# Re-spacing the gate projection across the first attention's steps, with the waits and PSUM tile order around it

A Trainium2 kernel in raw Bass, reviewed for correctness before it was run.

## The reference

~~~python
import jax, jax.numpy as jnp
from jax import lax
import numpy as np
D_MODEL = 1024
BATCH = 1
SEQ = 512
DEPTH = 1
CHUNK = 64
LEFT_CHUNKS = 8
BAND = (LEFT_CHUNKS + 1) * CHUNK
N_HEADS = 8
HEAD_DIM = 64
D_ATTN = N_HEADS * HEAD_DIM
D_CONV = 512
CONV_K = 31
MAX_REL = 128
D_FF = 2816
FFN_CONV_K = 3
EPS = 1e-6
NEG_INF = -1e30
IN_WIDTHS = (D_ATTN, D_ATTN, D_ATTN, D_CONV, D_CONV, D_MODEL, D_MODEL)
D_IN = D_ATTN * 3 + D_CONV * 2 + D_MODEL * 2
def rms_norm(x, g):
    xf = x.astype(jnp.float32)
    y = xf * lax.rsqrt(jnp.mean(xf * xf, axis=-1, keepdims=True) + EPS)
    return (y * g.astype(jnp.float32)).astype(x.dtype)
def layer_norm(x, g, b):
    xf = x.astype(jnp.float32)
    mu = jnp.mean(xf, axis=-1, keepdims=True)
    var = jnp.mean(jnp.square(xf - mu), axis=-1, keepdims=True)
    y = (xf - mu) * lax.rsqrt(var + EPS)
    return (y * g.astype(jnp.float32) + b.astype(jnp.float32)).astype(x.dtype)
def causal_dwconv(x, w, b):
    k = w.shape[0]
    y = lax.conv_general_dilated(
        x, w[:, None, :].astype(x.dtype), window_strides=(1,), padding=[(k - 1, 0)],
        dimension_numbers=('NWC', 'WIO', 'NWC'), feature_group_count=x.shape[-1])
    return y + b
def chunk_band(t):
    b, s, h, dh = t.shape
    nc = s // CHUNK
    tc = t.reshape(b, nc, CHUNK, h, dh)
    tp = jnp.pad(tc, ((0, 0), (LEFT_CHUNKS, 0), (0, 0), (0, 0), (0, 0)))
    band = jnp.stack([tp[:, j:j + nc] for j in range(LEFT_CHUNKS + 1)], axis=2)
    return band.reshape(b, nc, BAND, h, dh)
def chunked_rel_attention(q, k, v, rel_bias):
    b, s, _ = q.shape
    nc = s // CHUNK
    qc = q.reshape(b, nc, CHUNK, N_HEADS, HEAD_DIM)
    kb = chunk_band(k.reshape(b, s, N_HEADS, HEAD_DIM))
    vb = chunk_band(v.reshape(b, s, N_HEADS, HEAD_DIM))
    scores = jnp.einsum('bcqhd,bckhd->bhcqk', qc, kb).astype(jnp.float32) * (HEAD_DIM ** -0.5)
    qi = jnp.arange(CHUNK)
    kj = jnp.arange(BAND)
    rel = LEFT_CHUNKS * CHUNK + qi[:, None] - kj[None, :]
    idx = jnp.clip(rel, -MAX_REL, MAX_REL) + MAX_REL
    bias = rel_bias[:, idx].astype(jnp.float32)
    scores = scores + bias[None, :, None, :, :]
    key_chunk = jnp.arange(nc)[:, None] - LEFT_CHUNKS + (kj // CHUNK)[None, :]
    valid = key_chunk >= 0
    scores = jnp.where(valid[None, None, :, None, :], scores, NEG_INF)
    probs = jax.nn.softmax(scores, axis=-1).astype(v.dtype)
    out = jnp.einsum('bhcqk,bckhd->bcqhd', probs, vb)
    return out.reshape(b, s, D_ATTN)
def token_mixer(h, w_in, b_in, rel_bias, w_attn_o, w_dw, b_dw, g_ln, b_ln,
                w_conv_o, b_conv_o, w_mix_o):
    z = h @ w_in + b_in
    splits = list(np.cumsum(IN_WIDTHS)[:-1])
    q, k, v, glu_a, glu_b, gate_a, gate_b = jnp.split(z, splits, axis=-1)
    a = chunked_rel_attention(q, k, v, rel_bias) @ w_attn_o
    u = glu_a * jax.nn.sigmoid(glu_b)
    u = causal_dwconv(u, w_dw, b_dw)
    u = jax.nn.silu(layer_norm(u, g_ln, b_ln))
    cb = u @ w_conv_o + b_conv_o
    y = jax.nn.sigmoid(gate_a) * a + jax.nn.sigmoid(gate_b) * cb
    return y @ w_mix_o
def conv_ffn(h, w_up, w_dw, b_dw, w_down):
    u = causal_dwconv(h @ w_up, w_dw, b_dw)
    val, gt = jnp.split(u, 2, axis=-1)
    return (jax.nn.gelu(gt) * val) @ w_down
def first_inputs(seed: int = 0) -> dict:
    key = jax.random.key(seed)
    ks = jax.random.split(key, 26)
    L = DEPTH
    def nrm(k, shape, scale):
        return jax.random.normal(k, shape, jnp.float32) * scale
    def gain(k, shape):
        return 1.0 + 0.1 * jax.random.normal(k, shape, jnp.float32)
    return {
        "x": nrm(ks[0], (BATCH, SEQ, D_MODEL), 1.0),
        "c": nrm(ks[1], (BATCH, D_MODEL), 1.0),
        "w_ada": nrm(ks[2], (L, D_MODEL, 6 * D_MODEL), 0.5 * D_MODEL ** -0.5),
        "b_ada": nrm(ks[3], (L, 6 * D_MODEL), 0.01),
        "g_pre_mix": gain(ks[4], (L, D_MODEL)),
        "g_post_mix": gain(ks[5], (L, D_MODEL)),
        "w_in": nrm(ks[6], (L, D_MODEL, D_IN), D_MODEL ** -0.5),
        "b_in": nrm(ks[7], (L, D_IN), 0.01),
        "rel_bias": nrm(ks[8], (L, N_HEADS, 2 * MAX_REL + 1), 0.5),
        "w_attn_o": nrm(ks[9], (L, D_ATTN, D_MODEL), D_ATTN ** -0.5),
        "w_dw_conv": nrm(ks[10], (L, CONV_K, D_CONV), CONV_K ** -0.5),
        "b_dw_conv": nrm(ks[11], (L, D_CONV), 0.01),
        "g_conv_ln": gain(ks[12], (L, D_CONV)),
        "b_conv_ln": nrm(ks[13], (L, D_CONV), 0.01),
        "w_conv_o": nrm(ks[14], (L, D_CONV, D_MODEL), D_CONV ** -0.5),
        "b_conv_o": nrm(ks[15], (L, D_MODEL), 0.01),
        "w_mix_o": nrm(ks[16], (L, D_MODEL, D_MODEL), D_MODEL ** -0.5),
        "g_pre_ffn": gain(ks[17], (L, D_MODEL)),
        "g_post_ffn": gain(ks[18], (L, D_MODEL)),
        "w_up": nrm(ks[19], (L, D_MODEL, 2 * D_FF), D_MODEL ** -0.5),
        "w_dw_ffn": nrm(ks[20], (L, FFN_CONV_K, 2 * D_FF), FFN_CONV_K ** -0.5),
        "b_dw_ffn": nrm(ks[21], (L, 2 * D_FF), 0.01),
        "w_down": nrm(ks[22], (L, D_FF, D_MODEL), D_FF ** -0.5),
    }
def first_block(x, c, w_ada, b_ada, g_pre_mix, g_post_mix, w_in, b_in, rel_bias,
              w_attn_o, w_dw_conv, b_dw_conv, g_conv_ln, b_conv_ln, w_conv_o,
              b_conv_o, w_mix_o, g_pre_ffn, g_post_ffn, w_up, w_dw_ffn, b_dw_ffn,
              w_down):
    c_act = jax.nn.silu(c)
    for l in range(DEPTH):
        mod = c_act @ w_ada[l] + b_ada[l]
        sh_m, sc_m, gt_m, sh_f, sc_f, gt_f = [m[:, None, :] for m in jnp.split(mod, 6, axis=-1)]
        h = rms_norm(x, g_pre_mix[l]) * (1.0 + sc_m) + sh_m
        y = token_mixer(h, w_in[l], b_in[l], rel_bias[l], w_attn_o[l], w_dw_conv[l],
                        b_dw_conv[l], g_conv_ln[l], b_conv_ln[l], w_conv_o[l],
                        b_conv_o[l], w_mix_o[l])
        x = x + gt_m * rms_norm(y, g_post_mix[l])
        h = rms_norm(x, g_pre_ffn[l]) * (1.0 + sc_f) + sh_f
        y = conv_ffn(h, w_up[l], w_dw_ffn[l], b_dw_ffn[l], w_down[l])
        x = x + gt_f * rms_norm(y, g_post_ffn[l])
    return x
DEPTH_2 = 2
N_MIXERS = 2
PLE_DIM = 256
NEG_BIG = -1e30
A_HEADS = 16
A_KV_HEADS = 4
A_GROUP = A_HEADS // A_KV_HEADS
A_HEAD_DIM = D_MODEL // A_HEADS
A_WIDTH = A_HEADS * A_HEAD_DIM
A_KV_WIDTH = A_KV_HEADS * A_HEAD_DIM
A_IN = A_WIDTH + 2 * A_KV_WIDTH + A_WIDTH
WINDOW = 128
BLOCK = 128
B_HEADS = 16
B_NOPE = 64
B_ROPE = 32
B_VDIM = 64
B_WIDTH = B_HEADS * B_VDIM
Q_LORA = 384
KV_LORA = 256
B_IN = Q_LORA + KV_LORA + B_ROPE + B_WIDTH
ROPE_THETA = 10000.0
Q_BLOCK = 128
N_A = (DEPTH_2 + 1) // 2
N_B = DEPTH_2 // 2
def rms_norm_2(x, g):
    xf = x.astype(jnp.float32)
    y = xf * lax.rsqrt(jnp.mean(xf * xf, axis=-1, keepdims=True) + EPS)
    return (y * g.astype(jnp.float32)).astype(x.dtype)
def alibi_slopes(n):
    return 2.0 ** (-8.0 * jnp.arange(1, n + 1, dtype=jnp.float32) / n)
def rotate(x, cos, sin):
    half = x.shape[-1] // 2
    x1, x2 = x[..., :half], x[..., half:]
    return jnp.concatenate([x1 * cos - x2 * sin, x1 * sin + x2 * cos], axis=-1)
def windowed_gqa(u, w_in, sink, w_out):
    B_, S, _ = u.shape
    nb = S // BLOCK
    proj = u @ w_in
    q, k, v, z = jnp.split(proj, [A_WIDTH, A_WIDTH + A_KV_WIDTH, A_WIDTH + 2 * A_KV_WIDTH], axis=-1)
    q = q.reshape(B_, nb, BLOCK, A_KV_HEADS, A_GROUP, A_HEAD_DIM).swapaxes(0, 1)
    k = k.reshape(B_, S, A_KV_HEADS, A_HEAD_DIM)
    v = v.reshape(B_, S, A_KV_HEADS, A_HEAD_DIM)
    pad = ((0, 0), (BLOCK, BLOCK), (0, 0), (0, 0))
    kp = jnp.pad(k, pad)
    vp = jnp.pad(v, pad)
    scale = A_HEAD_DIM ** -0.5
    slopes = alibi_slopes(A_HEADS).reshape(A_KV_HEADS, A_GROUP)
    sink_l = sink.astype(jnp.float32).reshape(A_KV_HEADS, A_GROUP)
    qi = jnp.arange(BLOCK)
    kj = jnp.arange(3 * BLOCK)
    rel = (kj[None, :] - BLOCK) - qi[:, None]
    dist = jnp.abs(rel).astype(jnp.float32)
    in_window = jnp.abs(rel) <= WINDOW
    def block_fn(args):
        q_blk, b = args
        start = b * BLOCK
        k_blk = lax.dynamic_slice_in_dim(kp, start, 3 * BLOCK, axis=1)
        v_blk = lax.dynamic_slice_in_dim(vp, start, 3 * BLOCK, axis=1)
        s_pos = start - BLOCK + kj
        valid = in_window & ((s_pos >= 0) & (s_pos < S))[None, :]
        logits = jnp.einsum('bqkgd,bskd->bkgqs', q_blk, k_blk).astype(jnp.float32) * scale
        logits = logits - slopes[:, :, None, None] * dist
        logits = jnp.where(valid, logits, NEG_BIG)
        sink_col = jnp.broadcast_to(sink_l[None, :, :, None, None], logits.shape[:-1] + (1,))
        probs = jax.nn.softmax(jnp.concatenate([logits, sink_col], axis=-1), axis=-1)[..., :-1]
        return jnp.einsum('bkgqs,bskd->bqkgd', probs.astype(v_blk.dtype), v_blk)
    o = lax.map(block_fn, (q, jnp.arange(nb)))
    o = o.swapaxes(0, 1).reshape(B_, S, A_WIDTH)
    return (o * jax.nn.silu(z)) @ w_out
def mla(u, w_in, q_norm, w_qb, kv_norm, w_kvb, w_out):
    B_, S, _ = u.shape
    nb = S // Q_BLOCK
    proj = u @ w_in
    cq, ckv, k_rope, z = jnp.split(proj, [Q_LORA, Q_LORA + KV_LORA, Q_LORA + KV_LORA + B_ROPE], axis=-1)
    q = (rms_norm_2(cq, q_norm) @ w_qb).reshape(B_, S, B_HEADS, B_NOPE + B_ROPE)
    q_nope, q_rope = q[..., :B_NOPE], q[..., B_NOPE:]
    kv = (rms_norm_2(ckv, kv_norm) @ w_kvb).reshape(B_, S, B_HEADS, B_NOPE + B_VDIM)
    k_nope, v = kv[..., :B_NOPE], kv[..., B_NOPE:]
    half = B_ROPE // 2
    inv_freq = ROPE_THETA ** (-jnp.arange(half, dtype=jnp.float32) / half)
    ang = jnp.arange(S, dtype=jnp.float32)[:, None] * inv_freq[None, :]
    cos, sin = jnp.cos(ang).astype(u.dtype), jnp.sin(ang).astype(u.dtype)
    q_rope = rotate(q_rope, cos[:, None, :], sin[:, None, :])
    k_rope = rotate(k_rope, cos, sin)
    scale = (B_NOPE + B_ROPE) ** -0.5
    qn = q_nope.reshape(B_, nb, Q_BLOCK, B_HEADS, B_NOPE).swapaxes(0, 1)
    qr = q_rope.reshape(B_, nb, Q_BLOCK, B_HEADS, B_ROPE).swapaxes(0, 1)
    def block_fn(args):
        qn_b, qr_b = args
        logits = (jnp.einsum('bqhd,bshd->bhqs', qn_b, k_nope)
                  + jnp.einsum('bqhr,bsr->bhqs', qr_b, k_rope)).astype(jnp.float32) * scale
        probs = jax.nn.softmax(logits, axis=-1)
        return jnp.einsum('bhqs,bshd->bqhd', probs.astype(v.dtype), v)
    o = lax.map(block_fn, (qn, qr)).swapaxes(0, 1).reshape(B_, S, B_WIDTH)
    return (o * jax.nn.silu(z)) @ w_out
def second_inputs(seed: int = 0) -> dict:
    key = jax.random.key(seed)
    ks = jax.random.split(key, 18)
    f32 = jnp.float32
    nrm = lambda k, shape, s: jax.random.normal(k, shape, f32) * s
    gain = lambda k, shape: 1.0 + 0.05 * jax.random.normal(k, shape, f32)
    return {
        "x": jax.random.normal(ks[0], (BATCH, SEQ, D_MODEL), f32),
        "p": jax.random.normal(ks[1], (DEPTH_2, BATCH, SEQ, PLE_DIM), f32),
        "norm_g": gain(ks[2], (DEPTH_2, D_MODEL)),
        "a_w_in": nrm(ks[3], (N_A, D_MODEL, A_IN), D_MODEL ** -0.5),
        "a_sink": nrm(ks[4], (N_A, A_HEADS), 1.0),
        "a_w_out": nrm(ks[5], (N_A, A_WIDTH, D_MODEL), A_WIDTH ** -0.5),
        "b_w_in": nrm(ks[6], (N_B, D_MODEL, B_IN), D_MODEL ** -0.5),
        "b_q_norm": gain(ks[7], (N_B, Q_LORA)),
        "b_w_qb": nrm(ks[8], (N_B, Q_LORA, B_HEADS * (B_NOPE + B_ROPE)), Q_LORA ** -0.5),
        "b_kv_norm": gain(ks[9], (N_B, KV_LORA)),
        "b_w_kvb": nrm(ks[10], (N_B, KV_LORA, B_HEADS * (B_NOPE + B_VDIM)), KV_LORA ** -0.5),
        "b_w_out": nrm(ks[11], (N_B, B_WIDTH, D_MODEL), B_WIDTH ** -0.5),
        "ple_w": nrm(ks[12], (DEPTH_2, PLE_DIM, D_MODEL), PLE_DIM ** -0.5),
        "ple_norm_g": gain(ks[13], (DEPTH_2, D_MODEL)),
        "ple_w_gate": nrm(ks[14], (DEPTH_2, D_MODEL, D_MODEL), D_MODEL ** -0.5),
        "final_norm_g": gain(ks[15], (D_MODEL,)),
    }
def second_block(x, p, norm_g, a_w_in, a_sink, a_w_out, b_w_in, b_q_norm, b_w_qb,
              b_kv_norm, b_w_kvb, b_w_out, ple_w, ple_norm_g, ple_w_gate, final_norm_g):
    h = x
    for i in range(DEPTH_2):
        u = rms_norm_2(h, norm_g[i])
        j = i // N_MIXERS
        if i % N_MIXERS == 0:
            y = windowed_gqa(u, a_w_in[j], a_sink[j], a_w_out[j])
        else:
            y = mla(u, b_w_in[j], b_q_norm[j], b_w_qb[j], b_kv_norm[j], b_w_kvb[j], b_w_out[j])
        h = h + y
        gate = jax.nn.sigmoid(rms_norm_2(h, ple_norm_g[i]) @ ple_w_gate[i])
        h = h + (p[i] @ ple_w[i]) * gate
    return rms_norm_2(h, final_norm_g)
def setup_inputs(seed=0):
    out = dict(first_inputs(seed))
    for name, value in second_inputs(seed + 1).items():
        if name != "x":
            out[name + "_2"] = value
    return out
def reference(
    x, c, w_ada, b_ada, g_pre_mix, g_post_mix, w_in, b_in, rel_bias, w_attn_o, w_dw_conv,
    b_dw_conv, g_conv_ln, b_conv_ln, w_conv_o, b_conv_o, w_mix_o, g_pre_ffn, g_post_ffn, w_up,
    w_dw_ffn, b_dw_ffn, w_down, p_2, norm_g_2, a_w_in_2, a_sink_2, a_w_out_2, b_w_in_2,
    b_q_norm_2, b_w_qb_2, b_kv_norm_2, b_w_kvb_2, b_w_out_2, ple_w_2, ple_norm_g_2,
    ple_w_gate_2, final_norm_g_2,
):
    x = first_block(
        x, c, w_ada, b_ada, g_pre_mix, g_post_mix, w_in, b_in, rel_bias, w_attn_o, w_dw_conv,
        b_dw_conv, g_conv_ln, b_conv_ln, w_conv_o, b_conv_o, w_mix_o, g_pre_ffn, g_post_ffn,
        w_up, w_dw_ffn, b_dw_ffn, w_down,
    )
    return second_block(
        x, p_2, norm_g_2, a_w_in_2, a_sink_2, a_w_out_2, b_w_in_2, b_q_norm_2, b_w_qb_2,
        b_kv_norm_2, b_w_kvb_2, b_w_out_2, ple_w_2, ple_norm_g_2, ple_w_gate_2, final_norm_g_2,
    )
_drawn_inputs = setup_inputs
def setup_inputs(seed=0):
    import zlib
    import numpy as np
    out = dict(_drawn_inputs(seed))
    spreads = {}
    factors = {'b_ada': 3.992,
     'b_in': 8.0,
     'b_dw_conv': 8.0,
     'b_conv_ln': 8.0,
     'b_conv_o': 8.0,
     'b_dw_ffn': 8.0,
     'norm_g_2': 4.574,
     'a_sink_2': 64.0,
     'b_q_norm_2': 8.0,
     'b_kv_norm_2': 8.0,
     'ple_norm_g_2': 13.875}
    for name, (base, spread) in spreads.items():
        noise = np.random.default_rng([zlib.crc32(name.encode()), seed]).standard_normal(out[name].shape)
        drawn = base * np.exp(spread * noise) if base else spread * noise
        out[name] = __import__('jax').numpy.asarray(drawn.astype(out[name].dtype))
    for name, factor in factors.items():
        out[name] = (out[name] * factor).astype(out[name].dtype)
    return out
~~~

## The kernel before

This version passed the check below.

Parts that the change does not touch are left out, as marked.

~~~python
from contextlib import ExitStack
import numpy as np
import concourse.bass as bass
from concourse import mybir
F32 = mybir.dt.float32
F32R = mybir.dt.float32r
ALU = mybir.AluOpType
ACT = mybir.ActivationFunctionType
AX = mybir.AxisListType
P = 128
TOK = 512
D = 1024
KT = D // P
NT = TOK // P
EPS = 1e-6
H1 = 8
HD = 64
D_ATTN = H1 * HD
D_CONV = 512
CONV_K = 31
PAD = CONV_K - 1
CT = D_CONV // P
CHUNK = 64
MAX_REL = 128
D_FF = 2816
FT = D_FF // P
FFN_K = 3
A_HEADS, A_KV, A_GROUP = 16, 4, 4
WINDOW = 128
B_HEADS, B_NOPE, B_ROPE, B_V = 16, 64, 32, 64
Q_LORA, KV_LORA = 384, 256
QT, KVT = Q_LORA // P, KV_LORA // P
PLE = 256
PT_K = PLE // P
MASKED = -1e30
LOWEST = -3e38
CHW = KT * P
RAW = 2
SLOTS = 4
WEIGHT_LEAD = 3
LIN = 4
S_BANK, T_BANK = 4, 6
MOD_BANK, STAT_BANK = 6, 7
S2_BANK, S3_BANK = 4, 5
STAGES = [("ple", 4), ("glu", 8), ("qk", 8), ("v", 4), ("gates", 2 * KT), ("ac", KT), ("mix", KT), ("up", 2 * FT), ("down", FT),
# ... lines 46 to 48 left out
CH = {}
N_CHUNKS = 0
for _name, _n in STAGES:
    CH[_name] = N_CHUNKS
    N_CHUNKS += _n
VECS = [("c", KT), ("b_ada", 6 * KT), ("g_pre_mix", KT), ("g_post_mix", KT), ("b_in", 36), ("w_dw", CONV_K * CT),
        ("b_dw", CT), ("g_ln", CT), ("b_ln", CT), ("b_conv_o", KT), ("g_pre_ffn", KT), ("g_post_ffn", KT),
        ("w_dwf", FFN_K * 2 * FT), ("b_dwf", 2 * FT), ("norm_a", KT), ("norm_b", KT), ("q_norm", QT),
        ("kv_norm", KVT), ("ple_g0", KT), ("ple_g1", KT), ("final_g", KT)]
VO = {}
N_VECS = 0
for _name, _n in VECS:
    VO[_name] = N_VECS
    N_VECS += _n
BI_Q, BI_K, BI_V, BI_GA, BI_GB, BI_A, BI_B = 0, 4, 8, 12, 16, 20, 28
SQ = {}
_n = 0
for _name, _count in (("pre_mix", KT), ("conv", CT), ("mix", KT), ("down", KT), ("norm_a", KT), ("a_out", KT),
                      ("a_gate", KT), ("lora", QT + KVT), ("b_out", KT), ("b_gate", KT)):
    SQ[_name] = _n
    _n += _count
ADA_LATE = [2, 4, 3, 5]
def head_order():
    order = []
    for pair in range(A_KV // 2):
        for j in range(A_GROUP):
            order += [2 * pair * A_GROUP + j, (2 * pair + 1) * A_GROUP + j]
    return order
LN_SUM, LN_SUB, LN_SQUARE, LN_SCALE, LN_OUT = 17, 18, 20, 25, 28
ADA_FIRST = 2
TAP_LAG = 10
def tap_sequence():
    order = []
    for k in range(CONV_K + TAP_LAG):
        order += [(f, k) for f in range(2) if k < CONV_K] + ([(2, k - TAP_LAG)] if k >= TAP_LAG else [])
    return order
GLU_TAPS, QK_TAPS, V_TAPS = 10, 3, 5
FIRST_TAPS = 2 * GLU_TAPS + 8 * QK_TAPS + 4 * V_TAPS
def mixer_blocks(i):
    return [divmod(4 * i + b, KT) for b in range(4)] if i < NT * H1 else []
def mixer_tiles():
    order = []
    for i in range(NT * H1 + NT + 1):
        h, t = divmod(i, NT)
        if t == 0 and 2 <= h <= H1 + 1:
            order.append(("o", h - 2))
        order += [("g", f) for f, k in mixer_blocks(i) if k == KT - 1]
        if i == LN_SUM:
            order.append(("mean", 0))
        if i == LN_SQUARE + 3:
            order.append(("var", 0))
        if i % 8 == 3 and i >= 11:
            order.append(("l", i // 8 - 1))
    return order
def gate_piece(i):
    return divmod(i, KT) if 0 <= i < KT * (KT - 1) else None
def banded_tiles():
    order = []
    for i in range(NT * A_HEADS + NT + 1):
        h, t = divmod(i, NT)
        if t == 0 and 2 <= h <= A_HEADS + 1:
            order.append(("o", h - 2))
        if gate_piece(i) is not None and gate_piece(i)[1] == KT - 1:
            order.append(("z", gate_piece(i)[0] + 1))
    return order
def mla_pieces(h, t):
    pieces = []
    if h % 2 == 0 and t >= 1:
        pieces.append(("q", h + 2, t - 1, t))
    if h % 2 == 1 and t <= 1:
        pieces.append(("k", h + 1, t, t + 1))
    if h % 2 == 1 and t >= 2:
        pieces.append(("q", h + 2, t - 2, t - 1))
    if h % 2 == 0 and t == 0:
        pieces.append(("q", h + 1, QT - 1, QT))
    pieces = [p for p in pieces if p[1] < B_HEADS and not (h == 0 and t == 0)]
    if t >= 1 and 1 <= h <= B_HEADS:
        pieces.append(("o", h - 1, t - 1, t))
    if t == 0 and h >= 2:
        pieces.append(("o", h - 2, 3, 4))
    if t == 0 and h >= 3 and h % 2 == 1:
        pieces.append(("l", h // 2 - 1, 0, 1))
    return pieces
def mla_tiles():
    order = [("k", 0), ("q", 0)] + [("v", t) for t in range(2 * NT)] + [("q", 1)]
    for i in range(NT * B_HEADS + NT + 1):
        for kind, h, _, end in mla_pieces(*divmod(i, NT)):
            if end == {"k": KVT, "q": QT, "o": 4, "l": 1}[kind]:
                order.append((kind, h))
    return order
def build(nc, t_x, t_w, t_ada, t_vecs, t_ident, t_rope, t_rope_k, t_rel, t_alibi, t_sink, t_p, out, pl_store):
    with ExitStack() as ctx:
        def sb(name, shape, dt=F32):
            return ctx.enter_context(nc.sbuf_tensor(name, shape, dt))
        def sem(name):
            return ctx.enter_context(nc.semaphore(name))
# ... lines 145 to 184 left out
        ada_g = at("ada_g0", 96, [P, D]), at("ada_g1", 100, [P, D])
        acc_g = at("acc_g", 104, [P, D])
        acc_a = at("acc_a", 96, [P, 2, D])
        p_raw = at("p_raw", 48, [P, 2 * PT_K, TOK])
# ... lines 189 to 234 left out
        ps = ctx.enter_context(nc.psum_tensor("ps", [P, 8, TOK], F32))
# ... lines 236 to 261 left out
        R = h_ready
# ... lines 263 to 270 left out
        LT = {}
# ... lines 272 to 293 left out
        n_up = len(evicted)
        tmps_a = tmps_ahead + H1 // 2 + 2 * KT + FT
        LT["a_q"] = plan(KT, tmp_w, tmps_a)
        LT["a_k"] = plan(2, R["k_a"])
# ... lines 298 to 317 left out
        class Attn:
# ... lines 319 to 323 left out
            def step(self, i):
                pair, s = divmod(i, 2 * NT)
                return 2 * pair + s % 2, s // 2
            def turned(self, i):
# ... lines 328 to 333 left out
        causal = [(0, t + 1) for t in range(NT)]
        band = [(max(t - 1, 0), min(t + 2, NT)) for t in range(NT)]
        full = [(0, NT)] * NT
        n1 = NT * H1
        n2 = n1 + NT * A_HEADS
        attn1 = Attn(H1, 0, lambda h: (qk_hi[half(h), h // 2, :], qk_lo[half(h), h // 2, :]),
                     lambda h: (qk_hi[half(h), 4 + h // 2, :], qk_lo[half(h), 4 + h // 2, :]),
                     lambda h, s: (v_hi[:, s, P * (h // 2):P * (h // 2) + P], v_lo[:, s, P * (h // 2):P * (h // 2) + P]),
# ... lines 342 to 347 left out
        attn3 = Attn(B_HEADS, n2, lambda h: (q3_hi[0:96, h % 2, :], q3_lo[0:96, h % 2, :]),
                     lambda h: (k3_hi[0:96, h % 2, :], k3_lo[0:96, h % 2, :]),
                     lambda h, s: (vb_hi[:, s, P * (h // 2):P * (h // 2) + P], vb_lo[:, s, P * (h // 2):P * (h // 2) + P]),
                     p3, (pt3_hi, pt3_lo), full, lambda h: tile3["o", h], [[(s, 0, 2) for s in range(4)], [(s, 2, 4) for s in range(4)]],
                     lambda pair: tile3["l", pair], lambda pair: sq[:, pair % 2, :], H1 // 2)
        used_at = {}
        def chunks_of(name, tiles):
# ... lines 355 to 357 left out
        for f in range(2 * KT):
            used_at[CH["gates"] + f] = (lin_done, tile1["g", f] + 1)
        for name in ("glu", "qk", "mix", "up", "a_q", "a_k", "a_out", "a_gate", "b_c", "b_z", "b_out", "b_gate"):
            chunks_of(name, 1)
# ... lines 362 to 399 left out
        def _(pool):
# ... lines 401 to 432 left out
            for u in range(2 * KT):
                group, k = divmod(u, KT)
                acc = (acc_g, acc_p)[group]
                pool.wait_ge(ada_g_prod, u + 1)
                if k:
# ... lines 438 to 454 left out
            for u in range(16):
                if u == 0:
                    pool.wait_ge(lin_done, tile1["o", H1 - 1] + 1)
                if u == 3:
                    pool.wait_ge(mod_sum, 4)
# ... lines 460 to 531 left out
        def _(pe):
# ... lines 533 to 584 left out
                squares[0] += 1
            def added_squares(name):
                q = squares[0]
                assert q == SQ[name]
                begin_event()
                pe.wait_ge(sq_used, q + KT - 2)
                pe.matmul(ps[:, STAT_BANK, :], ones[:, :], sq[:, 0, :], start=True, stop=False).then_inc(sq_used, 1)
                pe.wait_ge(sq_ready, q + KT)
                pe.matmul(ps[:, STAT_BANK, :], ones[:, :], sq[:, 1, :], start=False, stop=True).then_inc(sq_used, 1)
                squares[0] += KT
            def mod_group(g, acc):
                pe.wait_ge(*((ada_g_used, (KT - 1) * (g - 1)) if g in (2, 3) else (ada_used, KT * (g + 1 if g < 2 else g - 1))))
                if g:
                    pe.wait_ge(mod_ready, g)
                for j in range(KT):
                    m = pe.matmul(ps[:, MOD_BANK, j:j + 1], acc[:, P * j:P * j + P], ones[:, 0:1], start=True, stop=True)
                m.then_inc(mod_sum, 1)
            def pair_scores(a, i):
                n = a.n0 + i
                if n:
                    pe.wait_ge(m_ready, n)
                h, t = a.step(i)
                b, e = a.spans[t]
                q = [cols(a.q(h + j), P * t) for j in range(2)]
                k = [cols(a.k(h + j), P * b, P * (e - b)) for j in range(2)]
                for part, (w, r) in enumerate(((0, 0), (0, 1), (1, 0))):
                    for j in range(2):
                        m = pe.matmul(ps[:, S_BANK + j, 0:P * (e - b)], q[j][w], k[j][r], start=(part == 0), stop=(part == 2))
                        if part == 2:
                            m.then_inc(s_done, 1)
            def half_values(a, i):
                pe.wait_ge(pt_ready, a.n0 + i + 1)
                (h, t), j = a.step(i), i % 2
                tile = a.lin(h // 2 * 2 + t // 2)
                if j == 0:
                    free_bank(tile)
                o = ps[:, tile % LIN, 2 * P * j:2 * P * j + 2 * P]
                keys = a.over_keys[t // 2]
                for c, (s, t0, t1) in enumerate(keys):
                    r = tuple(pt[:, s, 2 * P * j + P * t0:2 * P * j + P * t1] for pt in a.pt)
                    m = mm3(o[:, P * t0:P * t1], a.v(h, s), r, c == 0, c == len(keys) - 1, skip=True)
                m.then_inc(lin_done if j else v_half, 1)
            def turn(a, i):
                n = a.n0 + i
                if a is attn3:
                    pe.wait_ge(s_free, n - n2 + 1)
                elif a is attn1:
                    pe.wait_ge(e_done, n + 1)
                else:
                    pe.wait_ge(p_ready_act if i % 2 else p_ready, i // 2 + 1)
                if n >= 2:
                    pe.wait_ge(pt_ready, n - 1)
                b, e = a.spans[i % NT if a is attn3 else a.step(i)[1]]
                for s in range(b, e):
                    m = pe.transpose(ps[:, T_BANK + n % 2, P * s:P * s + P], a.p[:, n % 4, a.p_at + P * (s - b):a.p_at + P * (s - b) + P], ident[:, :])
                m.then_inc(t_done, 1)
            def inverses(a, pair):
                o = free_bank(a.inv(pair))
                pe.wait_ge(l_rows, a.pairs_ahead + pair + 1)
                for t in range(NT):
                    m = pe.transpose(o[:, P * t:P * t + P], a.spread(pair)[:, P * t:P * t + P], ident[:, :])
                m.then_inc(lin_done, 1)
            def pair_attention(a, after, between=None):
                pe.wait_ge(stat_free, events[0])
                for i in range(a.steps + NT + 1):
                    if i < a.steps and i % 2 == 0:
                        pair_scores(a, i)
                    if between is not None:
                        between(i)
# ... lines 654 to 657 left out
                    after(i)
                    if a is attn1 and i % 8 == 3 and i >= 11:
                        inverses(a, i // 8 - 1)
            def scores3(h, t):
# ... lines 662 to 668 left out
                if keys_half != 1:
                    pe.wait_ge(pt_ready, n2 + NT * h + 2 * (part + 1))
                    if part == 0:
                        free_bank(attn3.lin(h))
                o = ps[:, attn3.lin(h) % LIN, :]
                for i, (s, t0, t1) in enumerate(attn3.over_keys[part]):
                    if i // 2 == keys_half:
                        r = tuple(pt[:, s, P * t0:P * t1] for pt in attn3.pt)
                        m = mm3(o[:, P * t0:P * t1], attn3.v(h, s), r, i == 0, i == NT - 1, skip=True)
                if keys_half != 0:
                    m.then_inc((v_half, lin_done)[part], 1)
            def attention3(before, after):
                pe.wait_ge(stat_free, events[0])
                for i in range(attn3.steps + NT + 1):
                    h, t = divmod(i, NT)
                    if h < B_HEADS:
                        if t == 0:
                            before(h)
                        scores3(h, t)
                    if 0 <= i - 3 < attn3.steps:
                        turn(attn3, i - 3)
                    after(h, t)
            A, B = (a_hi, a_lo), (b_hi, b_lo)
            tiles("ple", KT, (p_hi, p_lo), R["p"], kt=PT_K, per=4)
            pe.wait_ge(ones_set, 1)
            for k in range(KT):
                square_sum(k, KT)
            tiles("ple", KT, (p_hi[:, PT_K:2 * PT_K, :], p_lo[:, PT_K:2 * PT_K, :]), R["p"], PT_K, kt=PT_K, per=4, first=KT)
            mod_group(0, acc_a[:, 0, :])
            mod_group(1, acc_a[:, 1, :])
            tiles("glu", 8, A, R["h1"])
            tiles("qk", 8, A)
            token_tiles(LT["v"], CH["v"], 4, A, D_ATTN, KT)
            pe.wait_ge(R["qk"], 8)
            pe.wait_ge(R["v"], NT)
            pe.wait_ge(conv_step, FIRST_TAPS)
            def gate_blocks(blocks):
                for f, k in blocks:
                    o = ps[:, tile1["g", f] % LIN, :]
                    if k == 0:
                        free_bank(tile1["g", f])
                    m = mm3(o, cols(weights(CH["gates"] + f), P * k), (a_hi[:, k, :], a_lo[:, k, :]), k == 0, k == KT - 1, skip=True)
                    if k == KT - 1:
                        m.then_inc(lin_done, 1)
            def conv_mean():
                o = free_bank(tile1["mean", 0])
                pe.wait_ge(conv_step, CONV_K * (CT - 1))
                pe.wait_ge(conv_step_p, CONV_K - 1)
                for k in range(CT):
                    m = pe.matmul(o, ones[:, :], c_acc[:, k, :], start=(k == 0), stop=(k == CT - 1), skip_group_check=True)
                m.then_inc(lin_done, 1)
            def conv_square(k):
                o = free_bank(tile1["var", 0]) if k == 0 else ps[:, tile1["var", 0] % LIN, :]
                pe.wait_ge(sq_ready, squares[0] + 1)
                m = pe.matmul(o, ones[:, :], sq[:, squares[0] % 2, :], start=(k == 0), stop=(k == CT - 1), skip_group_check=True)
                m.then_inc(sq_used if k < CT - 1 else lin_done, 1)
                squares[0] += 1
            def first_gates(i):
                gate_blocks(mixer_blocks(i)[0:2])
            def mixer_rest(i):
                gate_blocks(mixer_blocks(i)[2:4])
                if i == LN_SUM:
                    conv_mean()
                if i in (LN_SQUARE + 1, LN_SQUARE + 3):
                    conv_square(i - LN_SQUARE - 1)
                    conv_square(i - LN_SQUARE)
            pair_attention(attn1, mixer_rest, first_gates)
            pe.wait_ge(pt_ready, n1)
            pe.wait_ge(R["o1"], H1 // 2)
            mod_group(2, acc_g)
            for f in range(KT):
                w = weights(CH["ac"] + f)
                for j, src in enumerate(((qk_hi, qk_lo), (cv_hi, cv_lo))):
                    o = free_bank(LT["ac"] + 2 * f + j)
                    for k in range(CT):
                        if j:
                            pe.wait_ge(R["cv"], k + 1)
                        m = mm3(o, cols(w, P * (CT * j + k)), (src[0][:, k, :], src[1][:, k, :]), k == 0, k == CT - 1)
                    m.then_inc(lin_done, 1)
                if f == 0:
                    mod_group(3, acc_p)
            mod_group(4, acc_b)
            tiles("mix", KT, (y_hi, y_lo), R["y"])
            def residual_sums():
                def total(at, src, start=True, stop=True):
                    return pe.matmul(ps[:, at, :], ones[:, :], src, start=start, stop=stop, skip_group_check=True)
                q = squares[0]
                begin_event()
                pe.wait_ge(sq_used, q + KT - 2)
                total(STAT_BANK, sq[:, 0, :], stop=False).then_inc(sq_used, 1)
                pe.wait_ge(s2_used, KT - 2)
                total(S2_BANK, s2[:, 0, :], stop=False)
                pe.wait_ge(sq_ready, q + KT)
                total(STAT_BANK, sq[:, 1, :], start=False).then_inc(sq_used, 1)
                pe.wait_ge(s2_ready, KT)
                total(S2_BANK, s2[:, 1, :], start=False).then_inc(s2_sum, 1)
                pe.wait_ge(s3_ready, KT - 1)
                total(S3_BANK, s3[:, 0, :]).then_inc(s3_sum, 1)
                pe.wait_ge(mod_ready, 5)
                pe.wait_ge(s0_used, KT - 1)
                total(MOD_BANK, s0[:, 0, :]).then_inc(s0_sum, 1)
                squares[0] += KT
            def together(name, src, ready, between=None):
                def block(j, k):
# ... lines 773 to 786 left out
            pe.wait_ge(x_sum_ready, 1)
            mod_group(5, acc_b)
            together("up", A, R["h2"])
            with pe.Fori(0, FT // 2 - 1) as i:
# ... lines 791 to 882 left out
            pe.wait_ge(R["kr"], 3)
            def project(tile, h, at, src, begin, end, n):
                w = weights(CH["b_h"] + h // 2)
                o = ps[:, tile % LIN, :]
                if begin == 0:
                    free_bank(tile)
                for k in range(begin, end):
                    m = mm3(o, cols(w, P * (at + k)), (src[0][:, k, :], src[1][:, k, :]), k == 0, k == n - 1, skip=True)
                if end == n:
                    m.then_inc(lin_done, 1)
            def queries(h, begin=0, end=QT):
                project(tile3["q", h], h, h % 2 * QT, (cq_hi, cq_lo), begin, end, QT)
            def keys(h, begin=0, end=KVT):
                project(tile3["k", h], h, 2 * QT, (ck_hi, ck_lo), begin, end, KVT)
            def value_tile(j):
                o = free_bank(tile3["v", j])
# ... lines 899 to 905 left out
            def mla_piece(h, t):
                if h == B_HEADS and t >= 1:
                    for k in (2 * t - 2, 2 * t - 1):
                        out_block("b", A, R["o3"], k)
                for kind, head, begin, end in mla_pieces(h, t):
                    if kind == "o":
                        if head == 0 and begin == 0:
                            pe.wait_ge(R["v_b"], 2 * NT)
                        values3(head, begin // 2, begin % 2)
                    elif kind == "l":
                        inverses(attn3, head)
                    else:
                        (queries if kind == "q" else keys)(head, begin, end)
            keys(0)
            queries(0)
# ... lines 921 to 927 left out
        def _(act):
# ... lines 929 to 940 left out
            def square(src, s, val, added=None):
                act.wait_ge(s, val)
                q = sqs[0]
                if q >= 2:
                    act.wait_ge(sq_used, q - 1)
                slot = q % 2 if added is None else min(added, 1)
                act.activation(sq[:, slot, :], src, ACT.Square).then_inc(sq_ready, 1)
                sqs[0] += 1
# ... lines 949 to 962 left out
            def exps(a, i):
                n = a.n0 + i
                h, t = divmod(i, NT) if a is attn3 else a.step(i)
                b, e = a.spans[t]
                w, c = P * (e - b), n % 4
# ... lines 968 to 1021 left out
            def attention3(outs, after, first):
                for i in range(attn3.steps + 2 * NT):
                    h, t = divmod(i, NT)
                    first(h, t)
                    if 0 <= i - 3 < attn3.steps:
                        turn_hi3(*divmod(i - 3, NT))
                    if h < B_HEADS:
                        exps(attn3, i)
# ... lines 1030 to 1083 left out
            def conv_products(n):
                for k in range(prods[0], min(prods[0] + n, CONV_K)):
                    src, w = u_pad[:, CT - 1, k:k + TOK], v("w_dw", k * CT + CT - 1)
                    if k == 0:
# ... lines 1088 to 1091 left out
                            act.wait_ge(conv_step_p, k - 2)
                        act.activation(sq[:, k % 2, :], src, ACT.Copy, scale=w).then_inc(conv_prod, 1)
                    prods[0] = k + 1
            for f in range(8):
                split(CH["qk"] + f + WEIGHT_LEAD)
                if f == 0:
                    act.wait_ge(R["halves"], 5)
                act.wait_ge(lin_done, LT["qk"] + f + 1)
                act.activation(qk_hi[:, f, :], ps[:, (LT["qk"] + f) % LIN, :], ACT.Identity, bias=qk_bias(f)).then_inc(hi_done, 1)
                conv_products(2)
            for j in range(4):
                split(CH["v"] + j + WEIGHT_LEAD)
                conv_products(3)
            act.wait_ge(pl_saved, 32)
            for t in range(NT):
                act.wait_ge(lin_done, LT["v"] + t + 1)
                act.activation(v_hi[:, t, :], ps[:, (LT["v"] + t) % LIN, :], ACT.Copy).then_inc(hi_done, 1)
            conv_products(CONV_K)
            act.wait_ge(R["halves"], 5)
            def gate_tanh1(f):
                if KT <= f < KT + 6:
                    act.wait_ge(s_done, 2 * NT * ((f - KT) // 2 + 1))
                act.wait_ge(lin_done, tile1["g", f] + 1)
                act.activation(x[:, f, :] if f < KT else gate_b[f - KT][:, :], ps[:, tile1["g", f] % LIN, :], ACT.Tanh,
                               bias=halves[:, f:f + 1], scale=0.5).then_inc(R["gate_t"], 1)
            def ada_product(u):
                k = u % KT
                act.wait_ge(ada_g_land[u % 2], 16 * (u // 2 + 1))
                if u == KT:
                    act.wait_ge(conv_step, CONV_K * (CT - 1))
                    act.wait_ge(conv_step_p, CONV_K - 1)
                act.activation(ada_g[u % 2][:, :] if k else (acc_g, acc_p)[u // KT][:, :], ada_g[u % 2][:, :], ACT.Copy,
                               scale=c_act[:, k:k + 1]).then_inc(ada_g_prod, 1)
            def mixer_step(i):
                if i % 2 == 0 and 2 <= i <= 4 * KT:
                    gate_tanh1(i // 2 - 1)
                if i % 2 == 0 and i < 4 * KT:
                    split(CH["gates"] + i // 2 + WEIGHT_LEAD)
                if i % 2 == 1 and 0 <= (i - ADA_FIRST) // 2 < 2 * KT and i >= ADA_FIRST:
                    ada_product((i - ADA_FIRST) // 2)
                if i in (LN_SQUARE, LN_SQUARE + 2):
                    for k in range(i - LN_SQUARE, i - LN_SQUARE + 2):
                        square(c_acc[:, k, :], R["ln_mean"], k + 1)
                if i == LN_SQUARE + 4:
                    ln_exp_set()
                    rsqrt(D_CONV)
                if i in (LN_SCALE + 1, LN_SCALE + 3):
                    for k in range(i - LN_SCALE - 1, i - LN_SCALE + 1):
                        act.wait_ge(R["ch"], k + 1)
                        if k >= 2:
                            act.wait_ge(R["cs"], k - 1)
                        act.activation(sq[:, k % 2, :], c_acc[:, k, :], ACT.Tanh).then_inc(R["cn_sig"], 1)
            pair_attention(attn1, out1_hi, mixer_step)
            act.wait_ge(R["cs"], CT)
            for k in range(CT):
                act.activation(cv_hi[:, k, :], c_acc[:, k, :], ACT.Copy).then_inc(hi_done, 1)
            def conv_out(f):
                tile = LT["ac"] + 2 * f + 1
                act.wait_ge(lin_done, tile + 1)
                act.activation(c_out[f % 2][:, :], ps[:, tile % LIN, :], ACT.Identity, bias=halves[:, 2 * KT + 2 * CT + f:2 * KT + 2 * CT + f + 1],
                               scale=0.5).then_inc(R["gate_c"], 1)
            conv_out(0)
            for f in range(KT):
                split(CH["ac"] + f + WEIGHT_LEAD)
                if f + 1 < KT:
                    conv_out(f + 1)
                if f == 0:
                    act.wait_ge(mod_sum, 4)
                hi_of_tmp(y_hi[:, f, :])
            ln_exp_set()
            for k in range(KT):
                split(CH["mix"] + k + WEIGHT_LEAD)
# ... lines 1164 to 1168 left out
                if k >= 2:
                    act.wait_ge(s2_used, k - 1)
                act.activation(s2[:, min(k, 1), :], y_f[:, k, :], ACT.Square).then_inc(s2_ready, 1)
                if 3 <= k < 7:
                    act.wait_ge(x_in, 32)
# ... lines 1174 to 1256 left out
            def gate_tanh(i):
                f, k = divmod(i, KT)
                if k == 1 and f + 1 < KT:
                    split(CH["a_z"] + f + 1 + WEIGHT_LEAD)
# ... lines 1261 to 1342 left out
        def _(dve):
# ... lines 1344 to 1373 left out
            def mod_unit():
# ... lines 1375 to 1386 left out
                else:
                    dve.wait_ge(ada_used, u)
                    dve.scalar_tensor_tensor(acc, src, c_act[:, k:k + 1], acc, ALU.mult, ALU.add).then_inc(ada_used, 1)
            def mod_group(g):
                grp = (1, 0, *ADA_LATE)[g]
                dve.wait_ge(mod_sum, g + 1)
# ... lines 1393 to 1402 left out
            def conv_taps(n):
                for i in range(taps[0], min(taps[0] + n, len(tap_order))):
                    taps[0] = i + 1
                    f, k = tap_order[i]
# ... lines 1407 to 1414 left out
            def pair_maxima(a, i):
# ... lines 1416 to 1419 left out
                dve.wait_ge(s_done, n + 1)
                if a is attn1:
                    if n >= 4:
                        dve.wait_ge(t_done, n - 3)
                    if t == 0:
                        dve.wait_ge(rel_ready, min(h, 3) + 1)
                        dve.wait_ge(rel_in[h % 4], 32 * (h // 4 + 1))
                    bias, least, dst = rel[h % 4][:, TOK - w:TOK], -LOWEST, p1[:, c, 0:w]
                else:
# ... lines 1429 to 1434 left out
                    if t == 0:
                        dve.tensor_copy(minus_s[:, n % 2, 0:1], least)
                dve.tensor_tensor_reduce(dst, ps[:, S_BANK + n % 2, 0:w], bias, -1.0, least, ALU.add, ALU.min, col[:, 0, c:c + 1]).then_inc(m_ready, 1)
            def maxima3(i):
                n = n2 + i
# ... lines 1440 to 1476 left out
            def pair_attention(a, half_out, after, pair_lo=None):
                for i in range(a.steps + 2 * NT):
# ... lines 1479 to 1488 left out
                    if i % 4 == 1 and i >= 9:
                        half_out(i // 4 - 2)
                    if a is attn1 and i % 8 == 5 and i >= 13:
                        divide1(i // 8 - 1)
                    after(i)
                    if a is attn1 and i % 8 == 0 and i >= 8 and i <= a.steps:
                        invert_sums(a, i // 8 - 1)
                    if a is attn1 and i % 8 == 1 and i >= 9:
                        spread_inverses(a, i // 8 - 1)
                    if pair_lo is not None and i % 8 == 7 and i >= 15:
                        pair_lo(i // 8 - 1)
            def attention3(half_out, after, first):
                for i in range(attn3.steps + 2 * NT):
                    h, t = divmod(i, NT)
                    first(h, t)
                    if t == 1 and h % 2 == 1 and 2 <= h < B_HEADS + 2:
# ... lines 1505 to 1523 left out
            for u in range(16):
# ... lines 1525 to 1527 left out
                if u == 3:
                    for k in range(PT_K, 2 * PT_K):
                        lo(p_lo[:, k, :], p_raw[:, k, :], p_hi[:, k, :], R["p"])
            mod_group(0)
            dve.wait_ge(mod_ready, 1)
            gain(0, "g_pre_mix", 1, 1.0)
            mod_group(1)
            r = wait_rs()
            dve.wait_ge(gains, 1)
# ... lines 1537 to 1555 left out
                    split(CH["glu"] + 2 * f + j + WEIGHT_LEAD)
                src = bank(LT["glu"] + 2 * f)
                dve.wait_ge(R["glu_sig"], f + 1)
                dve.scalar_tensor_tensor(u_pad[:, f, PAD:PAD + TOK], src, v("b_in", BI_GA + f), sig[:, :], ALU.add,
                                         ALU.mult).then_inc(R["glu"], 1)
                if f in (1, 2):
                    conv_taps(GLU_TAPS)
            dve.wait_ge(pl_saved, 32)
            for f in range(8):
                split(CH["qk"] + f + WEIGHT_LEAD)
                conv_taps(QK_TAPS)
                his[0] += 1
                src = bank(LT["qk"] + f)
                if f == 0:
                    dve.wait_ge(R["halves"], 5)
                dve.wait_ge(hi_done, his[0])
                dve.scalar_tensor_tensor(qk_lo[:, f, :], src, qk_bias(f), qk_hi[:, f, :].bitcast(F32), ALU.add, ALU.subtract
                                         ).then_inc(R["qk"], 1)
            for j in range(4):
                split(CH["v"] + j + WEIGHT_LEAD)
                conv_taps(V_TAPS)
            for t in range(NT):
                lo(v_lo[:, t, :], bank(LT["v"] + t), v_hi[:, t, :], R["v"])
            def out1(j):
                src, q = bank(attn1.lin(j)), slice(2 * P * (j % 2), 2 * P * (j % 2) + 2 * P)
                for h in range(2):
                    m = dve.tensor_copy(tmp[half(h), tmps[0] % 2, q], src[half(h), 2 * P * h:2 * P * h + 2 * P])
                m.then_inc(R["o1_half"], 1)
            def out1_lo(pair):
                his[0] += 1
                dve.wait_ge(hi_done, his[0])
                dve.scalar_tensor_tensor(qk_lo[:, pair, :], tmp[:, (tmps[0] - 1) % 2, :], v("b_in", BI_V + pair),
                                         qk_hi[:, pair, :].bitcast(F32), ALU.add, ALU.subtract).then_inc(R["o1"], 1)
            def mixer_step(i):
                if i % 2 == 0 and i < 4 * KT:
                    split(CH["gates"] + i // 2 + WEIGHT_LEAD)
                assert taps[0] >= FIRST_TAPS
                conv_taps(2)
                pair = range(2 * ((i - LN_SUB) % 2), 2 * ((i - LN_SUB) % 2) + 2)
                if i in (LN_SUB, LN_SUB + 1):
                    for k in pair:
                        dve.scalar_tensor_tensor(c_acc[:, k, :], bank(tile1["mean", 0]), -1.0 / D_CONV, c_acc[:, k, :], ALU.mult,
                                                 ALU.add).then_inc(R["ln_mean"], 1)
                if i == LN_SCALE:
                    r = wait_rs()
                    for k in range(CT):
                        dve.tensor_tensor(c_acc[:, k, :], c_acc[:, k, :], r, ALU.mult).then_inc(R["cn"], 1)
                if i == LN_SCALE + 1:
                    for k in range(CT):
                        dve.wait_ge(R["cn"], k + 1)
                        dve.tensor_scalar(c_acc[:, k, :], c_acc[:, k, :], halves[:, 2 * KT + k:2 * KT + k + 1],
                                          halves[:, 2 * KT + CT + k:2 * KT + CT + k + 1], ALU.mult, ALU.add).then_inc(R["ch"], 1)
                if i in (LN_OUT, LN_OUT + 2):
                    for k in range(i - LN_OUT, i - LN_OUT + 2):
                        dve.wait_ge(R["cn_sig"], k + 1)
                        dve.scalar_tensor_tensor(c_acc[:, k, :], sq[:, k % 2, :], 1.0, c_acc[:, k, :], ALU.add, ALU.mult).then_inc(R["cs"], 1)
            assert tmps[0] == tmps_ahead
            def divide1(pair):
                inv = bank(attn1.inv(pair))
                dve.wait_ge(R["o1_half"], 2 * pair + 2)
                slot = tmp_slot()
                dve.tensor_tensor(slot, slot, inv, ALU.mult).then_inc(tmp_w, 1)
            pair_attention(attn1, out1, mixer_step, out1_lo)
            mod_group(2)
            dve.wait_ge(mod_ready, 3)
            gain(1, "g_post_mix", 2, 0.0)
            for k in range(CT):
                lo(cv_lo[:, k, :], c_acc[:, k, :], cv_hi[:, k, :], R["cv"])
            for f in range(KT):
                split(CH["ac"] + f + WEIGHT_LEAD)
# ... lines 1626 to 1628 left out
                if f == 0:
                    mod_group(3)
                for _ in range((2, *[1] * (KT - 2), 0)[f]):
                    mod_unit()
# ... lines 1633 to 1635 left out
                lo_of_tmp(y_lo[:, f, :], y_hi[:, f, :], R["y"])
            mod_group(4)
            def cross_product(n):
                dve.wait_ge(x_in, 32)
# ... lines 1640 to 1679 left out
            for k in range(KT):
# ... lines 1681 to 1690 left out
                if k == 0:
                    split(CH["up"] + WEIGHT_LEAD)
            mod_group(5)
            dve.wait_ge(mod_ready, 6)
            gain(3, "g_post_ffn", 5, 0.0)
# ... lines 1696 to 1810 left out
            def gate_tile(i):
                f, k = divmod(i, KT)
                if k == 0 and f < KT:
                    dve.wait_ge(lin_done, z_at[f] + 1)
# ... lines 1815 to 1940 left out
def _weight_stream(i):
# ... lines 1942 to 1973 left out
    q, k, v, z = np.split(a, np.cumsum([D, 256, 256]), axis=1)
    order = head_order()
    out_tiles(q.reshape(D, A_HEADS, HD)[:, order].reshape(D, D))
    out_tiles(k)
    row_chunks(v, 4)
    out_tiles(z.reshape(D, A_HEADS, HD)[:, order].reshape(D, D))
    out_tiles(np.asarray(i["a_w_out_2"][0]).reshape(A_HEADS, HD, D)[order].reshape(D, D))
    out_tiles(i["ple_w_gate_2"][0])
    b = np.asarray(i["b_w_in_2"][0])
# ... lines 1983 to 2010 left out
def kernel(**inputs):
# ... lines 2012 to 2036 left out
    args = [nc.dram_tensor(n, a.shape, mybir.dt.from_np(a.dtype), kind="ExternalInput").ap() for n, a in arrays.items()]
    args.append(nc.dram_tensor("out_0", (P, KT, TOK), F32, kind="ExternalOutput").ap())
    pl_store = nc.dram_tensor("pl_store", (2, P, KT, TOK), F32, kind="Internal").ap()
# ... lines 2040 to 2044 left out
~~~

## The change

The 128 gate-projection blocks used to run at four per step and were finished before the tail of the first attention. They now run at four per step up to step 25 and two per step after that, and the last four fill the Tensor engine's wait at the end. The PSUM tile order, the tanh evictions and the weight splits are all derived from the same `mixer_blocks` schedule. The wait for V moves to the first values product, and the third modulation sum moves ahead of the wait for the attention output.

~~~diff
--- before.py
+++ after.py
@@ -83,17 +83,22 @@
         order += [(f, k) for f in range(2) if k < CONV_K] + ([(2, k - TAP_LAG)] if k >= TAP_LAG else [])
     return order
 GLU_TAPS, QK_TAPS, V_TAPS = 10, 3, 5
 FIRST_TAPS = 2 * GLU_TAPS + 8 * QK_TAPS + 4 * V_TAPS
+MIXER_STEPS = NT * H1 + NT + 1
+LAST_BLOCKS = 4
 def mixer_blocks(i):
-    return [divmod(4 * i + b, KT) for b in range(4)] if i < NT * H1 else []
+    full = 25
+    begin, end = (4 * j if j <= full else min(4 * full + 2 * (j - full) + (LAST_BLOCKS if j > MIXER_STEPS else 0), 2 * KT * KT) for j in (i, i + 1))
+    return [divmod(b, KT) for b in range(begin, end)]
 def mixer_tiles():
     order = []
-    for i in range(NT * H1 + NT + 1):
+    for i in range(MIXER_STEPS + 1):
         h, t = divmod(i, NT)
-        if t == 0 and 2 <= h <= H1 + 1:
+        order += [("g", f) for f, k in mixer_blocks(i)[0:2] if k == KT - 1]
+        if t == 0 and 2 <= h <= H1 + 1 and i < MIXER_STEPS:
             order.append(("o", h - 2))
-        order += [("g", f) for f, k in mixer_blocks(i) if k == KT - 1]
+        order += [("g", f) for f, k in mixer_blocks(i)[2:] if k == KT - 1]
         if i == LN_SUM:
             order.append(("mean", 0))
         if i == LN_SQUARE + 3:
             order.append(("var", 0))
@@ -615,8 +620,10 @@
             def half_values(a, i):
                 pe.wait_ge(pt_ready, a.n0 + i + 1)
                 (h, t), j = a.step(i), i % 2
                 tile = a.lin(h // 2 * 2 + t // 2)
+                if a is attn1 and i == 2:
+                    pe.wait_ge(R["v"], NT)
                 if j == 0:
                     free_bank(tile)
                 o = ps[:, tile % LIN, 2 * P * j:2 * P * j + 2 * P]
                 keys = a.over_keys[t // 2]
@@ -699,9 +706,8 @@
             tiles("glu", 8, A, R["h1"])
             tiles("qk", 8, A)
             token_tiles(LT["v"], CH["v"], 4, A, D_ATTN, KT)
             pe.wait_ge(R["qk"], 8)
-            pe.wait_ge(R["v"], NT)
             pe.wait_ge(conv_step, FIRST_TAPS)
             def gate_blocks(blocks):
                 for f, k in blocks:
                     o = ps[:, tile1["g", f] % LIN, :]
@@ -725,18 +731,19 @@
                 squares[0] += 1
             def first_gates(i):
                 gate_blocks(mixer_blocks(i)[0:2])
             def mixer_rest(i):
-                gate_blocks(mixer_blocks(i)[2:4])
+                gate_blocks(mixer_blocks(i)[2:])
                 if i == LN_SUM:
                     conv_mean()
                 if i in (LN_SQUARE + 1, LN_SQUARE + 3):
                     conv_square(i - LN_SQUARE - 1)
                     conv_square(i - LN_SQUARE)
             pair_attention(attn1, mixer_rest, first_gates)
             pe.wait_ge(pt_ready, n1)
+            gate_blocks(mixer_blocks(MIXER_STEPS))
+            mod_group(2, acc_g)
             pe.wait_ge(R["o1"], H1 // 2)
-            mod_group(2, acc_g)
             for f in range(KT):
                 w = weights(CH["ac"] + f)
                 for j, src in enumerate(((qk_hi, qk_lo), (cv_hi, cv_lo))):
                     o = free_bank(LT["ac"] + 2 * f + j)
@@ -1122,12 +1129,14 @@
                     act.wait_ge(conv_step_p, CONV_K - 1)
                 act.activation(ada_g[u % 2][:, :] if k else (acc_g, acc_p)[u // KT][:, :], ada_g[u % 2][:, :], ACT.Copy,
                                scale=c_act[:, k:k + 1]).then_inc(ada_g_prod, 1)
             def mixer_step(i):
-                if i % 2 == 0 and 2 <= i <= 4 * KT:
-                    gate_tanh1(i // 2 - 1)
-                if i % 2 == 0 and i < 4 * KT:
-                    split(CH["gates"] + i // 2 + WEIGHT_LEAD)
+                for f, k in mixer_blocks(i - 1) if i else ():
+                    if k == KT - 1:
+                        gate_tanh1(f)
+                for f, k in mixer_blocks(i):
+                    if k == 0:
+                        split(CH["gates"] + f + WEIGHT_LEAD)
                 if i % 2 == 1 and 0 <= (i - ADA_FIRST) // 2 < 2 * KT and i >= ADA_FIRST:
                     ada_product((i - ADA_FIRST) // 2)
                 if i in (LN_SQUARE, LN_SQUARE + 2):
                     for k in range(i - LN_SQUARE, i - LN_SQUARE + 2):
@@ -1586,10 +1595,11 @@
                 dve.wait_ge(hi_done, his[0])
                 dve.scalar_tensor_tensor(qk_lo[:, pair, :], tmp[:, (tmps[0] - 1) % 2, :], v("b_in", BI_V + pair),
                                          qk_hi[:, pair, :].bitcast(F32), ALU.add, ALU.subtract).then_inc(R["o1"], 1)
             def mixer_step(i):
-                if i % 2 == 0 and i < 4 * KT:
-                    split(CH["gates"] + i // 2 + WEIGHT_LEAD)
+                for f, k in mixer_blocks(i):
+                    if k == 0:
+                        split(CH["gates"] + f + WEIGHT_LEAD)
                 assert taps[0] >= FIRST_TAPS
                 conv_taps(2)
                 pair = range(2 * ((i - LN_SUB) % 2), 2 * ((i - LN_SUB) % 2) + 2)
                 if i in (LN_SUB, LN_SUB + 1):
~~~

## The check

The check is the build for the chip, then a run in the instruction-level simulator with its race detector on. The run must end, and the outputs must be finite and agree with the reference within bounds. The ways it can end:

A. it passes
B. a data race: two accesses to the same memory (SBUF, PSUM or DRAM) that nothing orders, a PSUM bank conflict among them
C. a semaphore race: a wait that different increments can meet, or an increment or clear that is not ordered with a wait and can change what the wait sees
D. deadlock or hang: instructions wait on each other for ever, whether the build finds the cycle, the simulator stops, or the run times out
E. NaN or inf turns up in an output or on the way
F. wrong values: finite, but they differ from the reference by more than the check allows
G. a read of memory that was never written or still holds another tile's data, or an access out of bounds
H. the build refuses the kernel: no space, an operand or instruction that the hardware rules do not allow, or a check of the builder such as low-precision accumulation
I. the chip stops the program with an error

## The review, before the run

**Block coverage.** `MIXER_STEPS` is 37.
- Steps 0 to 24 take four blocks each, which covers blocks 0 to 99. Steps 25 to 36 take two each, 100 to 123.
- `mixer_blocks(37)` runs from 124 to min(130, 128), so it holds four blocks. Step 38 is empty. Every block appears once.
- Tiles g12 to g15 begin at steps 24, 27, 31 and 35. They end at 26, 30, 34 and 37.

**Tile order against `lin_done`.** In each PE step the order is `between` (blocks `[0:2]`), values, `after` (blocks `[2:]`, mean, var), then `inverses`. `mixer_tiles` lists completions in that order.
- From step 24 the relative numbers are o4=20, g12=21, l2=22, o5=23, g13=24, o6=25, g14=26, l3=27, o7=28, g15=29.
- The total is still 30 tiles. Up to o4 the order is as before.

**Bank reuse.** Tile n waits for the eviction of tile n-4.
- g13 (step 27) needs o4, which DVE evicts at step 25.
- o5 (27) needs var, which ACT consumes at 24. l2 (27) needs g11, ACT step 24.
- g14 (31) needs l2, freed by `divide1(2)` at DVE step 29. o6 (31) needs g12, ACT 27.
- g15 (35) needs o6, DVE 33. o7 (35) needs g13, ACT 31. l3 (35) needs o5, DVE 29.
- The first four `ac` tiles need g14, l3, o7 and g15. All come from work already issued.

No begin waits for a tile that PE finishes later, so there is no cycle here.

**Evictions and splits.**
- `gate_tanh1(f)` runs one step after its tile completes, so f=15 lands at ACT step 38. DVE's loop has 40 steps and `pair_lo` for pair 3 sits at step 39. The matching ACT output for that pair must follow `divide1(3)` at step 37, so ACT very likely reaches 38.
- The splits still number 16. The one at tile f needs tile f-1 done, through `used_at`. Those ends (23, 26, 30, 34) precede steps 24, 27, 31, 35.
- The `s_done` guard for f=12 and f=13 is 24, long met.

**V wait.** Scores use only Q and K, which `R["qk"]` still guards. Gate tiles taking V's banks should wait through `free_bank`. The first values call is i=2, where `pe.wait_ge(R["v"], NT)` now stands. DVE's low part waits for ACT's high part, so that one wait covers both operands.

**Earlier `mod_group(2)`.** It writes bank 6, which is also `T_BANK`. `pe.wait_ge(pt_ready, n1)` still precedes it, and `turn` uses the same semaphore to reuse those banks. `ada_g_used` and `mod_ready` guard `acc_g` and the previous sum. `R["o1"]` still precedes the first read of the attention output.

**Later writers over A.** g15 now reads `a_hi`/`a_lo` after o7.
- ACT's writes after the mixer follow `gate_tanh1(15)`. DVE's follow `mod_sum` 3. Both come after the last gate block.
- Pool is different. `pool.wait_ge(lin_done, tile1["o", H1 - 1] + 1)` used to imply every mixer tile and no longer covers g15.
- This is safe unless the late modulation buffers overlap A or g15's weights. Naming o7 fits buffers freed by the values product. The separate `mod_sum` 4 wait at u=3 fits a ring that partly overlaps `acc_g`, which is live beside A. The addresses are not shown.

**DMA order.** The last splits moved from steps 26, 28, 30 to 27, 31, 35, while `ada_product(15)` stays at 33. A shared load queue that puts that load behind a chunk needing the split at 35 would hang. That is possible, but it needs a particular placement.

**Numerics.** Start and stop flags and the order of k are unchanged. Each open group has its own bank.

**Least trusted place:** Pool's wait on o7, then the load order for the `ada_g` tiles.

Chances: A 85%, B 6%, C 1%, D 5%, E 0.5%, F 1%, G 0.5%, H 1%, I 0%.

Forecast: A

## The result

The version passed the check. It also gave the right result on a Trainium2 chip.

## An earlier try

An earlier version of this change deadlocked:

~~~text
DeadlockException: Deadlock detected!
simulate(): machine quiescent with 9 timeline(s) still parked — deadlock:
  core 0 I-11090: parked on SemWait { wait: SyncWait { sync_type: semaphore, id: 177, ant_name: Some("pt_hi_done"), wait_mode: sem_ge_imm, wait_value: Some(17), wait_reg: None }, receive_overhead_ns: 7 }
  core 0 I-11092: parked on DeviceAcquire { device: Engine { engine: DVE, component: WAIT_STAGE }, role: OTHER, parts: DeviceParts { mask: 65535, mode: 0 } }
  core 0 I-11094: parked on DeviceAcquire { device: Engine { engine: DVE, component: WAIT_STAGE }, role: OTHER, parts: DeviceParts { mask: 65535, mode: 0 } }
  core 0 I-11096: parked on DeviceAcquire { device: Engine { engine: DVE, component: WAIT_STAGE }, role: OTHER, parts: DeviceParts { mask: 65535, mode: 0 } }
  core 0 I-11098: parked on DeviceAcquire { device: Engine { engine: DVE, component: WAIT_STAGE }, role: OTHER, parts: DeviceParts { mask: 65535, mode: 0 } }
  core 0 I-13482: parked on SemWait { wait: SyncWait { sync_type: semaphore, id: 118, ant_name: Some("w_lo_done"), wait_mode: sem_ge_reg, wait_value: None, wait_reg: Some("SP_tmp_155") }, receive_overhead_ns: 0 }
[cut]
~~~

From that version to this one:

~~~diff
--- before.py
+++ after.py
@@ -81,20 +81,20 @@
     order = []
     for k in range(CONV_K + TAP_LAG):
         order += [(f, k) for f in range(2) if k < CONV_K] + ([(2, k - TAP_LAG)] if k >= TAP_LAG else [])
     return order
 GLU_TAPS, QK_TAPS, V_TAPS = 10, 3, 5
 FIRST_TAPS = 2 * GLU_TAPS + 8 * QK_TAPS + 4 * V_TAPS
 MIXER_STEPS = NT * H1 + NT + 1
 LAST_BLOCKS = 4
 def mixer_blocks(i):
-    inside = 2 * KT * KT - LAST_BLOCKS
-    begin, end = (min(inside * j // MIXER_STEPS + (LAST_BLOCKS if j > MIXER_STEPS else 0), 2 * KT * KT) for j in (i, i + 1))
+    full = 25
+    begin, end = (4 * j if j <= full else min(4 * full + 2 * (j - full) + (LAST_BLOCKS if j > MIXER_STEPS else 0), 2 * KT * KT) for j in (i, i + 1))
     return [divmod(b, KT) for b in range(begin, end)]
 def mixer_tiles():
     order = []
     for i in range(MIXER_STEPS + 1):
         h, t = divmod(i, NT)
         order += [("g", f) for f, k in mixer_blocks(i)[0:2] if k == KT - 1]
         if t == 0 and 2 <= h <= H1 + 1 and i < MIXER_STEPS:
             order.append(("o", h - 2))
         order += [("g", f) for f, k in mixer_blocks(i)[2:] if k == KT - 1]
~~~

## Which parts matter

Each of these was run through the same check:

- the change without its part at lines 619 to 619 (from `if j == 0:`) of the kernel before: passed the check
- the change without its part at lines 703 to 703 (from `pe.wait_ge(R["v"], NT)`) of the kernel before: passed the check

## Why

**Four blocks per step until the convolution norm's two PSUM sums are past.** The earlier try decides this point. It spread 124 blocks evenly with `inside * j // MIXER_STEPS`, about 3.35 per step. Block 64, the first of gate tile 8, then falls in step 19 among blocks 63 to 66, inside `mixer_blocks(i)[0:2]`.

- Counting completions in that version gives `mean` number 11 and gate tile 8 number 15. With `LIN = 4` they share a bank.
- Tensor engine order in step 19: `between(i)`, which opens tile 8, then the left-out lines, then `after(i)`. The call of `turn` must be in those lines, since the rest of the loop is printed.
- Vector engine order: `mean` is last read in `mixer_step(19)` (`i in (LN_SUB, LN_SUB + 1)`), called by `after(i)` late in its step.
- The log has instructions stuck behind `pt_hi_done` at 17, by its name and value a wait on the 17th turned tile.

With a lag of three steps, as printed for `attention3`, that tile is turned in the Tensor engine's step 19. PE then waits for the mean's reads before it turns tile 16, and the Vector engine waits for tile 16 before it reads the mean. The Tensor engine's parked line is cut and the lag in `pair_attention` is left out, so this is the reading that fits, not one the log proves. SP's wait on `w_lo_done` fits as a consequence, because the Vector engine's splits come later in its queue.

In this version blocks 0 to 99 sit exactly where the passing kernel had them. `mean` is number 13, and its bank is next taken by gate tile 10 (number 17) in step 20, one step after the mean's last read.

**The stretched tail.** Each late opening follows its bank's release by at least two steps:

- Gate tile 13 opens in step 27 and needs o4, copied out at step 25.
- Gate tile 14 opens in 31 and needs l2, used by `divide1(2)` at 29.
- Gate tile 15 opens in 35 and needs o6, copied out at 33.

A schedule that opened one of them in the step of its own release, before the turn, could repeat the cycle (not run).

**One schedule for every engine.** `mixer_tiles`, `gate_blocks`, `gate_tanh1` and `split` all derive from `mixer_blocks`. `mixer_tiles` now also separates `[0:2]` from `[2:]`, because gate tiles 12, 13 and 14 finish in `first_gates`. No `o` tile ends in those steps, so the numbering would survive there either way. The last tile ends in `gate_blocks(mixer_blocks(MIXER_STEPS))` and is read by ACT at step 38. The pass shows that ACT's left-out loop reaches it.

**The wait for V.** The change passed with its added `pe.wait_ge(R["v"], NT)` at `i == 2` left out, and also with the old wait kept in place. The new wait is therefore not what keeps this version correct under the check. The likely cover is `free_bank`: gate tiles 0 to 3 should take V's banks and all open by step 6, before the first values product at step 7. The lines that plan those tiles are left out. `pt_ready` is a second possible cover.

**Modulation sum.** `mod_group(2, acc_g)` writes bank 6, which `turn` also uses. `pe.wait_ge(pt_ready, n1)` still precedes it, and `R["o1"]` still precedes the first read of the attention output.

**Not settled.** Pool still waits for `tile1["o", H1 - 1] + 1`, which no longer covers gate tile 15. The race detector raised nothing, but the buffers that this wait protects are not shown. Whether they are disjoint or another wait orders them is open.

## On a chip

The chip run gave the right result, so nothing about correctness is left open for that run, but no timing is shown and the gain from the new spacing is unknown. In general a chip run also tests PSUM bank sharing: the Trainium skill's PSUM page says two engines in one bank and quadrant at once raise an error and can corrupt data, without any stall.

## The review in hindsight

The forecast was right. The step that decided it was "Up to o4 the order is as before." That holds because the first 100 blocks keep their steps, and it carries over the bank rotation around `mean` and `var`, where the earlier try most likely broke. The tail was then closed tile by tile against the step of each release, and those numbers are correct.

One gap is real. The review said "No begin waits for a tile that PE finishes later, so there is no cycle here." That test alone is too weak: in the earlier try the gate tile most likely waited for `mean`, which PE had already finished, and the cycle ran through the Vector engine's read of it and a later turn on PE. What protects the stretched tail is the margin in steps between release and reopening, which the review's list does give.

The V wait was called safe because it covers both operands. The run without it shows that it was not needed to pass the check. The review's own remark that gate tiles "should wait through `free_bank`" is the likelier reason.

## What to carry to other kernels

When work is re-spaced over the steps of a software pipeline, recompute the tile order and, for each bank, compare the step that reopens it with the step in which another engine last reads it. A reopening in the same step can close a cycle through work that the waiting engine issues later in that step, even when the tile itself is long finished. Keeping the stretch with the tightest reuse exactly as in the passing version, and thinning only after it, got past the deadlock here.
